# A change to a kernel

A Trainium2 kernel in Tile. Each change is traced through the code before it is run; then its result is given, and at the end why.

## The inputs

From the reference program:

~~~python
D_MODEL = 1024
BATCH = 1
SEQ = 256
DEPTH = 1
ATTN_HEADS = 8
ATTN_WIDTH = D_MODEL // 2
ATTN_HEAD_DIM = ATTN_WIDTH // ATTN_HEADS
MLSTM_HEADS = 4
MLSTM_WIDTH = D_MODEL - ATTN_WIDTH
MLSTM_HEAD_DIM = MLSTM_WIDTH // MLSTM_HEADS
IN_COLS = 3 * ATTN_WIDTH + 2 * MLSTM_WIDTH
CONV_WIDTH = 4
MLSTM_CHUNK = 64
MOBA_BLOCK = 256
MOBA_TOPK = 3
MOBA_QCHUNK = 32
D_FF = ((8 * D_MODEL // 3 + 127) // 128) * 128
N_MOD = 9
EPS = 1e-6
kernel_name = 'hymba_moba_mlstm_macaron_adaln'
_first_inputs = setup_inputs
_narrow_inputs = setup_inputs
~~~

The reference program's inputs, by name, type and shape:

~~~text
x: float32 [1, 256, 1024]
c: float32 [1, 1024]
w_ada: float32 [1, 1024, 9216]
b_ada: float32 [1, 9216]
ffn1_norm: float32 [1, 1024]
ffn1_w_gate: float32 [1, 1024, 2816]
ffn1_w_up: float32 [1, 1024, 2816]
ffn1_w_down: float32 [1, 2816, 1024]
mix_norm: float32 [1, 1024]
w_in: float32 [1, 1024, 2560]
conv_w: float32 [1, 4, 512]
conv_b: float32 [1, 512]
w_q_m: float32 [1, 4, 128, 128]
w_k_m: float32 [1, 4, 128, 128]
w_v_m: float32 [1, 4, 128, 128]
w_if: float32 [1, 1536, 8]
b_if: float32 [1, 8]
mlstm_norm: float32 [1, 512]
mlstm_skip: float32 [1, 512]
attn_norm: float32 [1, 512]
w_out: float32 [1, 1024, 1024]
ffn2_norm: float32 [1, 1024]
ffn2_w_gate: float32 [1, 1024, 2816]
ffn2_w_up: float32 [1, 1024, 2816]
ffn2_w_down: float32 [1, 2816, 1024]
final_norm: float32 [1024]
~~~

## The kernel

This version passes the check below.

~~~python
from contextlib import ExitStack
import numpy as np
import concourse.bass as bass
import concourse.tile as tile
from concourse import mybir
from concourse._compat import with_exitstack
from concourse.masks import make_identity
F32 = mybir.dt.float32
F32R = mybir.dt.float32r
BF16 = mybir.dt.bfloat16
AF = mybir.ActivationFunctionType
ALU = mybir.AluOpType
AX = mybir.AxisListType
P = 128
T = 256
D = 1024
ND = 8
NF = 22
W = T + 2
NH = 4
AH = 8
EPS = 1e-6
NEG = -1e30
C_BADA = 0
C_N1 = 72
C_N2 = 80
C_N3 = 88
C_NF = 96
C_CW = 104
C_CB = 120
C_MN = 124
C_SK = 128
C_AN = 132
C_BIF = 136
NSM = 137
TC = {"schedule_with_timeline_sim": True}
class Ordered:
    def __init__(self, tc, eng):
        self.tc, self.eng, self.on = tc, eng, False
    def __getattr__(self, name):
        f = getattr(self.eng, name)
        def call(*a, **k):
            r = f(*a, **k)
            return self.tc.keep_in_program_order(r) if self.on else r
        return call
@with_exitstack
def layer(ctx: ExitStack, tc: tile.TileContext, i, out: bass.AP):
    nc = tc.nc
    act, dve, pool, pe = (Ordered(tc, e) for e in (nc.scalar, nc.vector, nc.gpsimd, nc.tensor))
    sp = nc.sync
    def ordered(on):
        for e in (act, dve, pool, pe):
            e.on = on
    ordered(True)
    cst = ctx.enter_context(tc.tile_pool(name="cst", bufs=1))
    wp = ctx.enter_context(tc.tile_pool(name="wp", bufs=1))
    tmp = ctx.enter_context(tc.tile_pool(name="tmp", bufs=3))
    psp = ctx.enter_context(tc.tile_pool(name="psp", bufs=1, space=bass.MemoryType.PSUM))
    cnt = [0]
    def nm(s):
        cnt[0] += 1
        return f"{s}_{cnt[0]}"
    BANKS = {"b": 2, "m": 2, "a": 4}
    def bank(tag):
        return psp.tile([P, 512], F32, tag=tag, name=nm("ps" + tag), bufs=BANKS[tag])
    def t256(tag="t", dt=F32, bufs=2):
        return tmp.tile([P, T], dt, tag=tag, name=nm(tag), bufs=bufs)
    def as32(ap):
        return ap.bitcast(F32)
    def const(shape, dt, name):
        return cst.tile(shape, dt, tag=name, name=name)
    def dma(out, in_):
        return tc.keep_in_program_order(sp.dma_start(out, in_))
    def tables(name):
        tc.keep_in_program_order(act.preload_act_table_set(name))
    c_row = wp.tile([1, D], F32, tag="ada", name="c_row", bufs=3)
    x_sb = const([P, ND, T], F32, "x")
    sm = const([P, NSM], F32, "sm")
    dma(c_row, i["c"])
    dma(x_sb[:, 0:4], i["x"][:, 0:4])
    dma(x_sb[:, 4:8], i["x"][:, 4:8])
    dma(sm, i["small"])
    ones_m = const([P, P], F32, "ones_m")
    dve.memset(ones_m, 1.0 / D)
    eps_t = const([P, 1], F32, "eps")
    dve.memset(eps_t, EPS)
    tables("natural_log_exp_and_others")
    zeros = wp.tile([P, 512], F32, tag="prod", name="zeros", bufs=1)
    dve.memset(zeros, 0.0)
    ones_r = const([P, P], F32R, "ones_r")
    dve.tensor_scalar(ones_r, ones_m, float(D), None, ALU.mult)
    c_hl = wp.tile([P, D], F32R, tag="whi", name="c_hl", bufs=5)
    for k in range(2):
        dve.tensor_copy(c_hl[:, k * 512:(k + 1) * 512], zeros)
    c_bc = const([P, D], F32, "c_bc")
    sq = wp.tile([P, 2048], F32, tag="raw", name="sq", bufs=4).rearrange("p (d t) -> p d t", t=T)
    pw = bank("a")
    def warm(n):
        for _ in range(n):
            pe.matmul(pw[:, 0:P], ones_m, ones_m, start=True, stop=True)
    warm(9)
    act.activation(c_hl[0:1], c_row, AF.Copy)
    dve.tensor_tensor(c_hl[32:33], c_row, as32(c_hl[0:1]), ALU.subtract)
    pc = [bank("m") for _ in range(2)]
    for k in range(2):
        pe.matmul(pc[k], ones_r, c_hl[:, k * 512:(k + 1) * 512], start=True, stop=True)
    warm(2)
    act.activation(c_bc[:, 0:512], pc[0], AF.Copy)
    dve.tensor_tensor(sq[:, 0:4], x_sb[:, 0:4], x_sb[:, 0:4], ALU.mult)
    dve.tensor_tensor(sq[:, 0:2], sq[:, 0:2], sq[:, 2:4], ALU.add)
    act.activation(sq[:, 4:8], x_sb[:, 4:8], AF.Square)
    act.activation(c_bc[:, 512:1024], pc[1], AF.Copy)
    dve.tensor_tensor(sq[:, 4:6], sq[:, 4:6], sq[:, 6:8], ALU.add)
    ident = const([P, P], F32, "ident")
    make_identity(nc, ident)
    ident_b = const([P, P], BF16, "ident_b")
    make_identity(nc, ident_b)
    maskq = const([P, P], BF16, "maskq")
    pool.memset(maskq, 0.0)
    pool.affine_select(out=maskq, in_=maskq, compare_op=ALU.is_ge, fill=NEG, base=0,
                       pattern=[[-1, P]], channel_multiplier=1)
    maskt = const([P, T], F32, "maskt")
    pool.memset(maskt, 0.0)
    pool.affine_select(out=maskt, in_=maskt, compare_op=ALU.is_ge, fill=NEG, base=0,
                       pattern=[[1, T]], channel_multiplier=-1)
    ohc = const([P, NH, NH], F32, "ohc")
    pool.memset(ohc, 0.0)
    for h in range(NH):
        pool.memset(ohc[:, h, h:h + 1], 1.0)
    oh32 = const([36, NH, P], F32, "oh32")
    pool.memset(oh32, 0.0)
    for base in (0, 32):
        pool.affine_select(out=oh32, in_=oh32, compare_op=ALU.not_equal, fill=1.0, base=base,
                           pattern=[[1, NH], [0, P]], channel_multiplier=-1)
    ohr = const([36, NH, P], F32R, "ohr")
    dve.tensor_copy(ohr, oh32)
    SP = 1024
    chunks = [i["gu1"][n] for n in range(NF)]
    chunks += [i["dn1"][n] for n in range(11)]
    chunks += [i["wxm"][n] for n in range(2)]
    chunks += [i["wqk"][0], i["wqk"][1], i["wv"][0], i["wqk"][2], i["wqk"][3], i["wv"][1]]
    chunks += [i["wz"][n] for n in range(2)] + [i["wout"][n] for n in range(4)]
    chunks += [i["guA2"][n] for n in range(4)]
    chunks += [i["guB2"][n] for n in range(NF - 3)]
    chunks += [i["dn2"][n] for n in range(11)]
    raws, parts, used = [], [], [0]
    def raw_tile():
        return wp.tile([P, 2048], F32, tag="raw", name=nm("raw"), bufs=4)
    def load_to(n):
        while len(raws) <= min(n, len(chunks) - 1):
            src = chunks[len(raws)]
            n1 = src.shape[-1]
            raw = raw_tile()[:, 0:n1]
            cuts = 1 if len(raws) > 3 else 2
            for k in range(cuts):
                sl = slice(k * n1 // cuts, (k + 1) * n1 // cuts)
                dma(raw[:, sl], src[:, sl])
            raws.append(raw)
    def split_piece():
        if not parts or len(parts[-1]) * SP >= raws[len(parts) - 1].shape[-1]:
            parts.append([])
        raw, w = raws[len(parts) - 1], parts[-1]
        b = len(w) * SP
        m = min(SP, raw.shape[-1] - b)
        hi = wp.tile([P, SP], F32R, tag="whi", name=nm("whi"), bufs=5)
        lo = wp.tile([P, SP], F32R, tag="wlo", name=nm("wlo"), bufs=5)
        src = raw[:, b:b + m]
        act.activation(hi[:, 0:m], src, AF.Copy)
        dve.tensor_tensor(lo[:, 0:m], src, as32(hi[:, 0:m]), ALU.subtract)
        w.append((hi, lo))
    def split_to(n):
        n = min(n, len(chunks) - 1)
        while len(parts) <= n or len(parts[n]) * SP < raws[n].shape[-1]:
            split_piece()
    def weights(ahead=3):
        n = used[0]
        used[0] += 1
        load_to(n + ahead)
        split_to(n + 1)
        return parts[n]
    def part(w, b0, n):
        hi, lo = w[b0 // SP]
        b0 %= SP
        return hi[:, b0:b0 + n], lo[:, b0:b0 + n]
    def mm3(ps, w, b0, xh, xl, start, stop):
        hi, lo = part(w, b0, P)
        pe.matmul(ps, hi, xh, start=start, stop=False, skip_group_check=True)
        pe.matmul(ps, lo, xh, start=False, stop=False, skip_group_check=True)
        pe.matmul(ps, hi, xl, start=False, stop=stop, skip_group_check=True)
    mod = const([P, 72], F32, "mod")
    b1 = const([P, 72], F32, "b1")
    dve.tensor_scalar(b1, sm[:, 0:72], 1.0, None, ALU.add)
    gs = [const([P, ND], F32, f"gs{k}") for k in range(3)]
    sh = [const([P, ND], F32, f"sh{k}") for k in range(3)]
    gt = [const([P, ND], F32, f"gt{k}") for k in range(3)]
    NCOL = [C_N1, C_N2, C_N3]
    def ada(col, on_pool=False):
        t = wp.tile([P, D], F32, tag="ada", name=nm("ada"), bufs=3)
        dma(t, i["ada"][col])
        junk = wp.tile([P, D], BF16, tag="junk", name=nm("junk"), bufs=1)
        dve.scalar_tensor_tensor(junk, t, 1.0, c_bc, ALU.mult, ALU.mult,
                                 accum_out=mod[:, col:col + 1])
    def ada_gate_fin(k):
        s0 = 24 * k + 16
        dve.tensor_tensor(gt[k], mod[:, s0:s0 + 8], b1[:, s0:s0 + 8], ALU.add)
        if k != 1:
            dve.tensor_scalar(gt[k], gt[k], 0.5, None, ALU.mult)
    def scale_fin(k, a=0, b=ND, eng=dve):
        s0 = 24 * k + 8
        if b - a == 1:
            eng.tensor_scalar(gs[k][:, a:b], mod[:, s0 + a:s0 + b], b1[:, s0 + a:s0 + b],
                              sm[:, NCOL[k] + a:NCOL[k] + b], ALU.add, ALU.mult)
            return
        t = tmp.tile([P, ND], F32, tag="fin", name=nm("fin"), bufs=2)
        dve.tensor_tensor(t[:, a:b], mod[:, s0 + a:s0 + b], b1[:, s0 + a:s0 + b], ALU.add)
        dve.tensor_tensor(gs[k][:, a:b], t[:, a:b], sm[:, NCOL[k] + a:NCOL[k] + b], ALU.mult)
    def shift_fin(k, a=0, b=ND, eng=dve):
        s0 = 24 * k
        eng.tensor_tensor(sh[k][:, a:b], mod[:, s0 + a:s0 + b], sm[:, s0 + a:s0 + b], ALU.add)
    def ada_jobs(col, fin):
        r = [lambda on, c=c: ada(col + c, on) for c in range(8)]
        last = r[7]
        r[7] = lambda on: (last(on), fin())
        return r
    def scale_jobs(k):
        return ada_jobs(24 * k + 8, lambda: scale_fin(k))
    def shift_jobs(k):
        return ada_jobs(24 * k, lambda: shift_fin(k))
    def gate_jobs(k):
        return ada_jobs(24 * k + 16, lambda: ada_gate_fin(k))
    def newton(r0, v, shape, tag, eps=EPS):
        q = tmp.tile(shape, F32, tag="nw" + tag, name=nm("nw"), bufs=1)
        dve.scalar_tensor_tensor(q, r0, -0.5, r0, ALU.mult, ALU.mult)
        dve.scalar_tensor_tensor(q, v, eps, q, ALU.add, ALU.mult)
        dve.scalar_tensor_tensor(r0, q, 1.5, r0, ALU.add, ALU.mult)
    def rstd_of(parts, ones=None, tag="m", pre=True, mid=None):
        ps = bank(tag)[:, 0:T]
        for n, s in enumerate(parts):
            pe.matmul(ps, ones_m if ones is None else ones, s, start=(n == 0), stop=(n == len(parts) - 1))
        r = t256("rr", bufs=2)
        l = t256("rl", bufs=1)
        if pre:
            tables("natural_log_exp_and_others")
        act.activation(l, ps, AF.Ln, bias=eps_t)
        act.activation(r, l, AF.Exp, scale=-0.5)
        if mid:
            mid()
        newton(r, ps, [P, T], "x")
        return r
    hh = const([P, ND, W], F32R, "hh")
    hl = const([P, ND, W], F32R, "hl")
    def norm_whole(k, d, r):
        t = const([P, T], F32, "h_whole")
        dve.scalar_tensor_tensor(t, x_sb[:, d], gs[k][:, d:d + 1], r, ALU.mult, ALU.mult)
        act.activation(t, t, AF.Identity, bias=sh[k][:, d:d + 1])
        return t
    def norm_h(k, d, r):
        t = t256("ht", bufs=3)
        dve.scalar_tensor_tensor(t, x_sb[:, d], gs[k][:, d:d + 1], r, ALU.mult, ALU.mult)
        act.activation(hh[:, d, 0:T], t, AF.Identity, bias=sh[k][:, d:d + 1])
        dve.scalar_tensor_tensor(hl[:, d, 0:T], t, sh[k][:, d:d + 1], as32(hh[:, d, 0:T]), ALU.add, ALU.subtract)
    def pre_h(k, d):
        act.activation(hh[:, d, 0:T], x_sb[:, d], AF.Copy, scale=gs[k][:, d:d + 1])
        dve.scalar_tensor_tensor(hl[:, d, 0:T], x_sb[:, d], gs[k][:, d:d + 1], as32(hh[:, d, 0:T]),
                                 ALU.mult, ALU.subtract)
    def pre_shift(k):
        for c in range(2):
            act.activation(hh[:, :, T + c], sh[k], AF.Copy)
            dve.tensor_tensor(hl[:, :, T + c], sh[k], as32(hh[:, :, T + c]), ALU.subtract)
    def hilo(hi, lo, src):
        act.activation(hi, src, AF.Copy)
        dve.tensor_tensor(lo, src, as32(hi), ALU.subtract)
    acc = const([P, T], F32, "acc")
    def add_sq(d, eng):
        s = t256("sq", bufs=3)
        act.activation(s, x_sb[:, d], AF.Square)
        if d == 0:
            eng.tensor_copy(acc, s)
        elif d < ND - 1:
            eng.tensor_tensor(acc, acc, s, ALU.add)
        return s
    def residual(d, ps, g, k):
        dve.scalar_tensor_tensor(x_sb[:, d], ps, g[:, d:d + 1], x_sb[:, d], ALU.mult, ALU.add)
        if k is None:
            s = add_sq(d, pool)
            pool.tensor_scalar(fin_u[0][:, d], x_sb[:, d], sm[:, C_NF + d:C_NF + d + 1], None, ALU.mult)
            return s
        if d == ND - 1:
            s = add_sq(d, pool)
            pre_h(k, d)
        else:
            pre_h(k, d)
            s = add_sq(d, pool)
        return s
    fin_u = [None]
    def finish(gh, gl, ft, g, u):
        s = t256("sl")
        act.activation(s, g, AF.Silu)
        m = t256("gm")
        dve.tensor_tensor(m, s, u, ALU.mult)
        hilo(gh[:, ft], gl[:, ft], m)
    def finish_pre(gh, gl, ft, g, u, r):
        c = tmp.tile([P, 1], F32, tag="col", name=nm("col"), bufs=3)
        act.activation(c, g[:, T:T + 1], AF.Copy)
        t = t256("ht", bufs=3)
        dve.tensor_tensor(t, r, g[:, 0:T], ALU.mult)
        s = t256("sl")
        act.activation(s, t, AF.Silu, bias=c)
        t2 = t256("ht", bufs=3)
        dve.tensor_tensor(t2, r, u[:, 0:T], ALU.mult)
        m = t256("gm")
        dve.scalar_tensor_tensor(m, t2, u[:, T:T + 1], s, ALU.add, ALU.mult)
        hilo(gh[:, ft], gl[:, ft], m)
    ring = ["b", "m", "a", "a", "b", "m", "a", "a"]
    def ffn(k, nxt):
        nfa = 3
        with tc.tile_pool(name=f"g{k}", bufs=1) as gp:
            g2 = gp.tile([P, NF, 2, T], F32R, name=f"g2{k}")
            gh, gl = g2[:, :, 0], g2[:, :, 1]
            if k == 0:
                half = gp.tile([P, 8, 2 * T], F32, name="half")
                def adas(d):
                    ada(d, d > 0)
                    ada(8 + d)
                def fins(d):
                    scale_fin(0, d, d + 1)
                    shift_fin(0, d, d + 1)
                    norm_h(0, d, r1)
                def first(w, ps, x):
                    for ft in range(8):
                        for g in range(2):
                            pe.matmul(ps[ft][:, g * T:(g + 1) * T], w[:, (ft * 2 + g) * P:(ft * 2 + g + 1) * P], x,
                                      start=(g == 0), stop=False, skip_group_check=True)
                def outer(w, ps, d, stop, done=None):
                    for ft in range(8):
                        for g in range(2):
                            mm3(ps[ft][:, g * T:(g + 1) * T], w, (ft * 2 + g) * P, hh[:, d, 0:T], hl[:, d, 0:T],
                                start=False, stop=stop)
                        if done:
                            done(ft)
                def inner(w, f2, pb, d0, stop):
                    for d in range(4):
                        for g in range(2):
                            mm3(pb[:, g * T:(g + 1) * T], w, ((f2 * 4 + d) * 2 + g) * P, hh[:, d0 + d, 0:T],
                                hl[:, d0 + d, 0:T], start=(d == 0 and g == 0), stop=(stop and d == 3))
                def keep(ft):
                    if ft % 2:
                        act.activation(half[:, ft], ps[ft], AF.Copy)
                    else:
                        dve.tensor_copy(half[:, ft], ps[ft])
                ps = [bank(t) for t in ring]
                r1 = rstd_of([sq[:, d] for d in (0, 1, 4, 5)], pre=False,
                             mid=lambda: (warm(16), ada(8), ada(0), load_to(0), scale_fin(0, 0, 1, pool),
                                         shift_fin(0, 0, 1, pool)))
                h0 = norm_whole(0, 0, r1)
                parts.append([raws[0][:, k * SP:(k + 1) * SP] for k in range(2)])
                used[0] += 1
                for d in range(4):
                    ordered(d == 0)
                    if d < 3:
                        adas(d + 1)
                        load_to(d + 1)
                        fins(d + 1)
                        split_to(d + 1)
                        w = parts[d]
                        used[0] += d > 0
                    else:
                        w = weights()
                    if d == 0:
                        first(raws[0], ps, h0)
                    else:
                        outer(w, ps, d, False, keep if d == 3 else None)
                    if d == 1:
                        hilo(hh[:, 0, 0:T], hl[:, 0, 0:T], h0)
                ps = [bank(t) for t in ring]
                for j in range(4):
                    w = weights()
                    adas(4 + j)
                    fins(4 + j)
                    for f2 in range(2):
                        inner(w, f2, ps[2 * j + f2], 0, False)
                for d in range(4, 8):
                    w = weights()
                    if d > 5:
                        side(1, 0)
                    outer(w, ps, d, d == 7)
                late = [lambda ft=ft, pb=pb: finish(gh, gl, 8 + ft, pb[:, 0:T], pb[:, T:2 * T])
                        for ft, pb in enumerate(ps)]
                for j in range(4):
                    late.pop(0)()
                    late.pop(0)()
                    w = weights()
                    side(1, 1)
                    for f2 in range(2):
                        ft = 2 * j + f2
                        pb = bank(ring[ft])
                        inner(w, f2, pb, 4, True)
                        o = half[:, ft]
                        dve.tensor_tensor(o, o, pb, ALU.add)
                        finish(gh, gl, ft, o[:, 0:T], o[:, T:2 * T])
                late = []
                nfa = 16
            else:
                ps = [bank(t) for t in ("b", "b", "a", "a", "a", "a")]
                for d in range(ND):
                    if d % 2 == 0:
                        w = weights()
                    for n in range(6):
                        mm3(ps[n][:, 0:W], w, (d % 2 * 6 + n) * P, hh[:, d], hl[:, d],
                            start=(d == 0), stop=(d == ND - 1))
                    if d == 3:
                        r = rstd_of([acc, nxt_sq[0]])
                late = [lambda ft=ft: finish_pre(gh, gl, ft, ps[2 * ft], ps[2 * ft + 1], r) for ft in range(3)]
            for ft in range(nfa, NF):
                if late:
                    late.pop(0)()
                w = weights()
                if late:
                    late.pop(0)()
                side(*QF[k])
                if k == 0:
                    pb = bank(ring[ft % 8])
                    for d in range(ND):
                        for g in range(2):
                            mm3(pb[:, g * T:(g + 1) * T], w, (d * 2 + g) * P, hh[:, d, 0:T], hl[:, d, 0:T],
                                start=(d == 0 and g == 0), stop=(d == ND - 1))
                    finish(gh, gl, ft, pb[:, 0:T], pb[:, T:2 * T])
                else:
                    pb = [bank("maba"[ft % 4 - 3]) for g in range(2)]
                    for g in range(2):
                        for d in range(ND):
                            mm3(pb[g][:, 0:W], w, (g * ND + d) * P, hh[:, d], hl[:, d],
                                start=(d == 0), stop=(d == ND - 1))
                    finish_pre(gh, gl, ft, pb[0], pb[1], r)
            tables("natural_log_exp_and_others")
            w, rest = None, []
            for d in range(ND):
                pd = bank(ring[d % 8])
                for ft in range(NF):
                    b = d * NF + ft
                    if b % 16 == 0:
                        w = weights()
                        side(*QD[k][b // 16 % 2])
                    hi, lo = part(w, (b % 16) * P, P)
                    pe.matmul(pd, hi, g2[:, ft], start=(ft == 0), stop=(ft == NF - 1), skip_group_check=True)
                    rest.append(lambda lo=lo, ft=ft, pd=pd: pe.matmul(
                        pd[:, 0:T], lo, gh[:, ft], start=False, stop=(ft == NF - 1), skip_group_check=True))
                    while rest and (ft < NF - 4 or ft == NF - 1):
                        rest.pop(0)()
                dve.scalar_tensor_tensor(x_sb[:, d], pd[:, T:2 * T], gt[k][:, d:d + 1], x_sb[:, d], ALU.mult, ALU.add)
                nxt_sq[0] = residual(d, pd[:, 0:T], gt[k], nxt)
                if d == 6 and nxt is not None:
                    pre_shift(nxt)
    nxt_sq = [None]
    QF, QD, jobs = ((1,), (), (0,)), (((1,), (1, 0)), ((), ()), ((), ())), []
    def side(*on):
        for o in on:
            if jobs:
                jobs.pop(0)(o)
    jobs += scale_jobs(1) + gate_jobs(0) + shift_jobs(1) + gate_jobs(1) + scale_jobs(2) + shift_jobs(2)
    ffn(0, 1)
    px = [bank("a") for _ in range(4)]
    for c in range(2):
        w = weights()
        side(1)
        for d4 in range(4):
            d = c * 4 + d4
            for h in range(NH):
                mm3(px[h][:, 0:W], w, d4 * 512 + h * P, hh[:, d], hl[:, d], start=(d == 0), stop=(d == 7))
            if d == 0:
                r = rstd_of([acc, nxt_sq[0]], pre=False)
    with tc.tile_pool(name="mix", bufs=1) as mp:
        mixer(tc, nc, i, mp, locals())
    with tc.tile_pool(name="fin", bufs=1) as fp:
        u = fin_u[0] = fp.tile([P, ND, T], F32, name="u_out")
        jobs += gate_jobs(2)
        ffn(2, None)
        r = rstd_of([acc, nxt_sq[0]], pre=False)
        r2 = r.unsqueeze(1).to_broadcast([P, 2, T])
        for d in range(0, ND, 2):
            dve.tensor_tensor(u[:, d:d + 2], u[:, d:d + 2], r2, ALU.mult)
            (sp, nc.scalar)[d // 2 % 2].dma_start(out[:, d:d + 2], u[:, d:d + 2])
def mixer(tc, nc, i, mp, L):
    act, dve, pool, pe, sp = L["act"], L["dve"], L["pool"], L["pe"], L["sp"]
    nm, bank, t256, as32, dma = L["nm"], L["bank"], L["t256"], L["as32"], L["dma"]
    weights, part, mm3, hilo = L["weights"], L["part"], L["mm3"], L["hilo"]
    sm, hh, hl, tmp, eps_t = L["sm"], L["hh"], L["hl"], L["tmp"], L["eps_t"]
    residual, newton, rstd_of, tables = L["residual"], L["newton"], L["rstd_of"], L["tables"]
    ident, ident_b, maskq, maskt, ohc, ohr = (L[k] for k in ("ident", "ident_b", "maskq", "maskt", "ohc", "ohr"))
    nxt_sq, r, px, acc2 = L["nxt_sq"], L["r"], L["px"], L["acc"]
    side, jobs = L["side"], L["jobs"]
    def mt(shape, name, dt=F32, tag=None, bufs=1):
        return mp.tile(shape, dt, name=nm(name), tag=tag or name, bufs=bufs)
    def tiles(*done):
        w = weights()
        for g in range(2):
            pb = bank("b")
            for d in range(8):
                mm3(pb[:, 0:W], w, (g * 8 + d) * P, hh[:, d], hl[:, d], start=(d == 0), stop=(d == 7))
            done[g](pb)
            yield
    def shifted(dst):
        def done(pb):
            col = tmp.tile([P, 1], F32, tag="col", name=nm("col"), bufs=3)
            act.activation(col, pb[:, T:T + 1], AF.Copy)
            t = t256("ht", bufs=3)
            dve.tensor_tensor(t, r, pb[:, 0:T], ALU.mult)
            act.activation(dst, t, AF.Identity, bias=col)
        return done
    ones_h = mt([P, P], "ones_h")
    pool.memset(ones_h, 2.0 / D)
    wTv = L["raw_tile"]()
    dma(wTv, i["wm"])
    wT = wTv[:, 0:1536].rearrange("p (n e) -> p n e", e=P)
    wv0 = wTv[:, 1536:2048].rearrange("p (n e) -> p n e", e=P)
    wif = tmp.tile([P, 12, 40], F32, tag="wif", name="wif", bufs=1)
    dma(wif, i["wif"])
    wfold = mt([P, 1344], "wfold", tag="cn")
    wg = wfold[:, 0:320].rearrange("p (n c) -> p n c", c=40)
    wqk = wfold[:, 320:832].rearrange("p (n c) -> p n c", c=P)
    wv = wfold[:, 832:1344].rearrange("p (n c) -> p n c", c=P)
    def fold():
        pg = bank("a")
        for h in range(NH):
            pe.matmul(pg[:, h * 40:(h + 1) * 40], wT[:, h], wif[:, h * 3], start=(h == 0), stop=False,
                      skip_group_check=True)
            pe.matmul(pg[:, h * 40:(h + 1) * 40], wT[:, 4 + h], wif[:, h * 3 + 1], start=False, stop=True,
                      skip_group_check=True)
            pe.matmul(pg[:, 160 + h * 40:160 + (h + 1) * 40], wT[:, 8 + h], wif[:, h * 3 + 2], start=False,
                      stop=True, skip_group_check=True)
        act.activation(wfold[:, 0:320], pg[:, 0:320], AF.Copy)
        pqk = bank("a")
        for h in range(NH):
            pe.matmul(pqk[:, h * P:(h + 1) * P], wT[:, h], wT[:, 4 + h], start=(h == 0), stop=(h == NH - 1),
                      skip_group_check=True)
        act.activation(wfold[:, 320:832], pqk, AF.Copy, scale=float(P) ** -0.5)
        vmean = mt([P, NH], "vmean")
        dve.tensor_reduce(vmean, wv0, AX.X, ALU.add)
        dve.tensor_scalar(vmean, vmean, 1.0 / P, None, ALU.mult)
        for h in range(NH):
            dve.tensor_scalar(wv[:, h], wv0[:, h], vmean[:, h:h + 1], None, ALU.subtract)
    xm = mt([P, NH, T + 3], "xm", tag="A")
    dve.memset(xm[:, :, 0:3], 0.0)
    xc = mt([P, NH, T], "xc")
    def conv(h):
        col = tmp.tile([P, 1], F32, tag="col", name=nm("col"), bufs=3)
        act.activation(col, px[h][:, T:T + 1], AF.Copy)
        t = t256("ht", bufs=3)
        dve.tensor_tensor(t, r, px[h][:, 0:T], ALU.mult)
        act.activation(xm[:, h, 3:T + 3], t, AF.Identity, bias=col)
        cv = t256("gm")
        cw = C_CW + h * 4
        pool.tensor_scalar(cv, xm[:, h, 0:T], sm[:, cw:cw + 1], sm[:, C_CB + h:C_CB + h + 1], ALU.mult, ALU.add)
        for k in range(1, 4):
            dve.scalar_tensor_tensor(cv, xm[:, h, k:k + T], sm[:, cw + k:cw + k + 1], cv, ALU.mult, ALU.add)
        act.activation(xc[:, h], cv, AF.Silu)
    vm = mt([P, 2, NH, P], "vm")
    def m_values():
        for s in range(2):
            pv = bank("m")
            for h in range(NH):
                pe.matmul(pv[:, h * P:(h + 1) * P], xm[:, h, 3 + s * P:3 + (s + 1) * P], wv[:, h],
                          start=(h == 0), stop=(h == NH - 1), skip_group_check=True)
            act.activation(vm[:, s], pv, AF.Copy)
    qk = mt([P, NH, T], "qk")
    def m_queries():
        for h2 in range(2):
            pq = bank("m")
            for h in (2 * h2, 2 * h2 + 1):
                pe.matmul(pq[:, h % 2 * T:(h % 2 + 1) * T], wqk[:, h], xc[:, h], start=(h % 2 == 0), stop=True,
                          skip_group_check=True)
            act.activation(qk[:, 2 * h2:2 * h2 + 2], pq, AF.Copy)
    rows = mt([36, T], "rows", F32R)
    dve.tensor_scalar(rows, maskt[0:36], 0.0, None, ALU.mult)
    def spread(src):
        act.activation(rows[0:4], src, AF.Copy)
        dve.tensor_tensor(rows[32:36], src, as32(rows[0:4]), ALU.subtract)
    st = {}
    lneps = mt([NH, 1], "lneps")
    pool.memset(lneps, float(np.log(EPS)))
    def gates():
        pgt = bank("m")
        for h in range(NH):
            pe.matmul(pgt[0:40, 0:T], wg[:, 4 + h], xm[:, h, 3:T + 3], start=(h == 0), stop=False,
                      skip_group_check=True)
            pe.matmul(pgt[0:40, 0:T], wg[:, h], xc[:, h], start=False, stop=(h == NH - 1), skip_group_check=True)
        bi, bf = sm[0:4, C_BIF:C_BIF + 1], sm[32:36, C_BIF:C_BIF + 1]
        ee = mt([NH, T], "ee", tag="R2")
        act.activation(ee, pgt[32:36, 0:T], AF.Abs, bias=bf)
        tables("natural_log_exp_and_others")
        act.activation(ee, ee, AF.Exp, scale=-1.0)
        gf = mt([NH, T], "gf", tag="R1")
        dve.tensor_scalar(gf, pgt[32:36, 0:T], bf, 0.0, ALU.add, ALU.min)
        lg = mt([NH, T], "lg", tag="R4")
        act.activation(lg, ee, AF.Ln, bias=1.0)
        u1 = mt([NH, T], "u1", tag="R3")
        dve.tensor_scalar(u1, ee, 1.0, -1.0, ALU.add, ALU.add)
        dve.tensor_tensor(u1, u1, ee, ALU.subtract)
        dve.tensor_tensor(gf, gf, u1, ALU.add)
        dve.tensor_tensor(gf, gf, lg, ALU.subtract)
        F = mt([NH, T], "F", tag="R2")
        dve.tensor_tensor_scan(F, gf, gf, 0.0, ALU.add, ALU.bypass)
        na = st["na"] = mt([NH, T], "na", tag="R3")
        dve.scalar_tensor_tensor(na, F, bi, pgt[0:4, 0:T], ALU.subtract, ALU.subtract)
        nM = mt([NH, T], "nM", tag="R4")
        dve.tensor_tensor_scan(nM, na, na, 0.0, ALU.min, ALU.bypass)
        spread(nM)
        em = st["em"] = mt([NH, T], "em", tag="R1")
        dve.tensor_tensor(em, nM, F, ALU.subtract)
        act.activation(em, em, AF.Exp, scale=2.0, bias=lneps)
        dve.tensor_scalar(em, em, 1e-30, 1e30, ALU.max, ALU.min)
    nac = mt([P, 8], "nac")
    wE = [mt([P, 384], f"wE{h}") for h in range(NH)]
    def decays():
        na = st["na"]
        pa = bank("m")
        for s in range(2):
            pe.matmul(pa[:, s * 4:s * 4 + 4], na[:, s * P:(s + 1) * P], ident[0:4, 0:4], start=(s == 0),
                      stop=(s == 1), skip_group_check=True)
        dve.tensor_copy(nac, pa[:, 0:8])
        for h2 in range(2):
            pM = bank("m")
            for h in (2 * h2, 2 * h2 + 1):
                pe.matmul(pM[:, h % 2 * T:(h % 2 + 1) * T], ohr[:, h], rows, start=(h % 2 == 0), stop=True,
                          skip_group_check=True)
            for h in (2 * h2, 2 * h2 + 1):
                for s in range(2):
                    n = T - s * P
                    dve.scalar_tensor_tensor(wE[h][:, s * T:s * T + n],
                                             pM[:, h % 2 * T + s * P:(h % 2 + 1) * T],
                                             nac[:, s * 4 + h:s * 4 + h + 1], maskt[:, 0:n], ALU.subtract, ALU.min)
                act.activation(wE[h], wE[h], AF.Exp)
    cn = mt([P, NH, T], "cn")
    def m_scores(h):
        pS = bank("m")
        pe.matmul(pS[:, 0:T], xc[:, h, 0:P], qk[:, h], start=True, stop=False, skip_group_check=True)
        pe.matmul(pS[:, T:384], xc[:, h, P:T], qk[:, h, P:T], start=False, stop=True, skip_group_check=True)
        dve.tensor_tensor(wE[h], wE[h], pS[:, 0:384], ALU.mult)
    def m_sums(h):
        if h == 0:
            st["prow"] = bank("a")
        prow = st["prow"]
        pn = bank("b" if h == 3 else "m")
        pe.matmul(pn[:, 0:T], vm[:, 0, h], wE[h][:, 0:T], start=True, stop=False, skip_group_check=True)
        pe.matmul(pn[:, P:T], vm[:, 1, h], wE[h][:, T:384], start=False, stop=True, skip_group_check=True)
        pe.matmul(prow[0:4, 0:T], ohc[:, h], wE[h][:, 0:T], start=(h == 0), stop=False, skip_group_check=True)
        pe.matmul(prow[0:4, P:T], ohc[:, h], wE[h][:, T:384], start=False, stop=(h == NH - 1),
                  skip_group_check=True)
        act.activation(cn[:, h], pn[:, 0:T], AF.Copy)
        s = st["sq", h] = t256("sq", bufs=3)
        act.activation(s, cn[:, h], AF.Square)
    def m_vars(h):
        pe.matmul(st["prow"][0:4, T:2 * T], ohc[:, h], st["sq", h], start=False, stop=(h == NH - 1),
                  skip_group_check=True)
    def m_factors():
        prow, em = st["prow"], st["em"]
        dd = mt([NH, T], "dd", tag="R2")
        act.activation(dd, prow[0:4, 0:T], AF.Square, scale=EPS ** 0.5)
        dve.tensor_tensor(dd, dd, em, ALU.max)
        vv = mt([NH, T], "vv", tag="R3")
        dve.scalar_tensor_tensor(vv, prow[0:4, T:2 * T], 1.0 / P, dd, ALU.mult, ALU.add)
        rs = mt([NH, T], "rs", tag="R1")
        act.activation(rs, vv, AF.Ln)
        act.activation(rs, rs, AF.Exp, scale=-0.5)
        newton(rs, vv, [NH, T], "r", 0.0)
        spread(rs)
    mix0 = [mt([P, T], name, F32R) for name in ("mix0h", "mix0l")]
    def mix(k):
        return mix0 if k == 0 else (hh[:, k, 0:T], hl[:, k, 0:T])
    zs = mt([P, NH, T], "zs")
    def z_silu(h2):
        z2 = zs[:, 2 * h2:2 * h2 + 2]
        tc.keep_in_program_order(act.activation(z2, z2, AF.Silu))
    def m_out_pre(h):
        dve.scalar_tensor_tensor(cn[:, h], cn[:, h], sm[:, C_MN + h:C_MN + h + 1], zs[:, h], ALU.mult, ALU.mult)
        pool.tensor_tensor(xc[:, h], xc[:, h], zs[:, h], ALU.mult)
    def m_spread():
        st["pb"] = [bank("b") for _ in range(2)]
        for h in range(NH):
            pe.matmul(st["pb"][h // 2][:, h % 2 * T:(h % 2 + 1) * T], ohr[:, h], rows, start=(h % 2 == 0), stop=True,
                      skip_group_check=True)
    def m_out(h):
        t1 = t256("ht", bufs=3)
        dve.tensor_tensor(t1, cn[:, h], st["pb"][h // 2][:, h % 2 * T:(h % 2 + 1) * T], ALU.mult)
        dve.tensor_tensor(t1, t1, xc[:, h], ALU.add)
        hilo(*mix(4 + h), t1)
    sc = 64 ** -0.5
    va = mt([P, 2, 512], "va")
    oa = mt([P, 4, T + 3], "oa", tag="A")
    def queries(j):
        qa, ka = st["qk", j] = mt([P, T], "qa", bufs=2), mt([P, T], "ka", bufs=2)
        return tiles(shifted(qa), shifted(ka))
    def scores(j):
        qa, ka = st["qk", j]
        ps = [bank("a"), bank("a")]
        for e in range(2):
            rw = slice(e * 64, e * 64 + 64)
            pe.matmul(ps[e][:, 0:P], qa[rw, 0:P], ka[rw, 0:P], start=True, stop=False,
                      skip_group_check=True)
            pe.matmul(ps[e][:, P:384], qa[rw, P:T], ka[rw], start=False, stop=False,
                      skip_group_check=True)
        for e in range(2):
            pe.matmul(ps[e][:, 0:P], ident_b, maskq, start=False, stop=True, skip_group_check=True)
            pe.matmul(ps[e][:, T:384], ident_b, maskq, start=False, stop=True, skip_group_check=True)
        mx = tmp.tile([P, 4], F32, tag="mx", name=nm("mx"), bufs=2)
        for e in range(2):
            dve.tensor_reduce(mx[:, e:e + 1], ps[e][:, 0:P], AX.X, ALU.max, negate=True)
            dve.tensor_reduce(mx[:, 2 + e:3 + e], ps[e][:, P:384], AX.X, ALU.max, negate=True)
        dve.tensor_scalar(mx, mx, sc, None, ALU.mult)
        pr = st["pr", j] = mt([P, 2, 384], "pr", bufs=2)
        su = tmp.tile([P, 4], F32, tag="su", name=nm("su"), bufs=2)
        ri = tmp.tile([P, 4], F32, tag="ri", name=nm("ri"), bufs=2)
        for e in range(2):
            act.activation(pr[:, e, 0:P], ps[e][:, 0:P], AF.Exp, bias=mx[:, e:e + 1], scale=sc,
                           accum_out=su[:, e:e + 1])
            act.activation(pr[:, e, P:384], ps[e][:, P:384], AF.Exp, bias=mx[:, 2 + e:3 + e], scale=sc,
                           accum_out=su[:, 2 + e:3 + e])
        dve.reciprocal(ri, su)
        for e in range(2):
            dve.tensor_scalar(pr[:, e, 0:P], pr[:, e, 0:P], ri[:, e:e + 1], None, ALU.mult)
            dve.tensor_scalar(pr[:, e, P:384], pr[:, e, P:384], ri[:, 2 + e:3 + e], None, ALU.mult)
    def values(c):
        v = [t256("gm"), t256("gm")]
        yield from tiles(shifted(v[0]), shifted(v[1]))
        pt = bank("a")
        for s in range(2):
            for g in range(2):
                pe.transpose(pt[:, (s * 2 + g) * P:(s * 2 + g + 1) * P], v[g][:, s * P:(s + 1) * P], ident)
        act.activation(va[:, :, c * T:(c + 1) * T], pt.rearrange("p (s c) -> p s c", s=2), AF.Copy)
        yield
    def turn(j):
        for e in range(2):
            pt = bank("a")
            for b in range(3):
                pe.transpose(pt[:, b * P:(b + 1) * P], st["pr", j][:, e, b * P:(b + 1) * P], ident)
            pT = st["pT", j, e] = mt([P, 384], "pT", tag=f"pT{e}", bufs=2)
            act.activation(pT, pt[:, 0:384], AF.Copy)
    def weigh(j):
        po = bank("a")
        for e in range(2):
            pT = st["pT", j, e]
            rw = slice(e * 64, e * 64 + 64)
            vs = slice(j * P + e * 64, j * P + e * 64 + 64)
            pe.matmul(po[rw, 0:T], va[:, 0, vs], pT[:, 0:T], start=True, stop=False, skip_group_check=True)
            pe.matmul(po[rw, P:T], va[:, 1, vs], pT[:, T:384], start=False, stop=True, skip_group_check=True)
        act.activation(oa[:, j, 0:T], po[:, 0:T], AF.Copy)
        s = st["osq"] = t256("sq", bufs=3)
        act.activation(s, oa[:, j, 0:T], AF.Square)
        if j == 0:
            pool.tensor_copy(acc2, s)
        elif j < 3:
            pool.tensor_tensor(acc2, acc2, s, ALU.add)
    def a_out():
        r2 = rstd_of([acc2, st["osq"]], ones_h, "a", pre=False)
        for j in range(4):
            o = oa[:, j, 0:T]
            dve.scalar_tensor_tensor(o, o, sm[:, C_AN + j:C_AN + j + 1], r2, ALU.mult, ALU.mult)
            if j == 0:
                hilo(*mix(0), o)
    side(1, 0)
    g = queries(0)
    conv(0)
    next(g)
    conv(1)
    next(g)
    fold()
    side(1, 0)
    g = queries(1)
    conv(2)
    next(g)
    conv(3)
    next(g)
    g0 = values(0)
    side(0, 1)
    next(g0)
    gates()
    next(g0)
    scores(0)
    m_queries()
    g = queries(2)
    side(0, 1)
    next(g)
    next(g0)
    m_values()
    decays()
    next(g)
    scores(1)
    turn(0)
    g = queries(3)
    side(0, 1)
    next(g)
    weigh(0)
    m_scores(0)
    m_scores(1)
    next(g)
    turn(1)
    scores(2)
    m_scores(2)
    g0 = values(1)
    side(0, 1)
    next(g0)
    weigh(1)
    scores(3)
    m_sums(0)
    next(g0)
    turn(2)
    m_scores(3)
    m_sums(1)
    g = tiles(shifted(zs[:, 0]), shifted(zs[:, 1]))
    side(1)
    next(g)
    next(g0)
    turn(3)
    weigh(2)
    for e in (pe, act, dve):
        e.on = True
    weigh(3)
    m_sums(2)
    m_vars(0)
    a_out()
    next(g)
    act.on = dve.on = False
    m_sums(3)
    m_vars(1)
    m_vars(2)
    for h in range(NH):
        act.activation(xc[:, h], xc[:, h], AF.Copy, scale=sm[:, C_SK + h:C_SK + h + 1])
    g = tiles(shifted(zs[:, 2]), shifted(zs[:, 3]))
    side(1)
    next(g)
    m_vars(3)
    m_factors()
    z_silu(0)
    next(g)
    z_silu(1)
    for h in range(NH):
        m_out_pre(h)
    for j in range(1, 4):
        hilo(*mix(j), oa[:, j, 0:T])
    po = [bank(t) for t in ("m", "m", "a", "a")]
    for c in range(4):
        w = weights()
        pe.on = c < 2
        for k2 in range(2):
            k = c * 2 + k2
            for d in range(8):
                mm3(po[d // 2][:, (d % 2) * T:(d % 2 + 1) * T], w, (k2 * 8 + d) * P, *mix(k),
                    start=(c == 0 and k2 == 0 and d % 2 == 0), stop=(c == 3 and k2 == 1))
                if (k, d) == (2, 7):
                    m_spread()
                    for h in range(NH):
                        m_out(h)
    side(*[0] * len(jobs))
    L["pre_shift"](2)
    for d in range(8):
        nxt_sq[0] = residual(d, po[d // 2][:, (d % 2) * T:(d % 2 + 1) * T], L["gt"][1], 2)
def _pack(a):
    f = np.float32
    def c(x):
        return np.ascontiguousarray(x)
    def cols(v):
        return v.reshape(-1, P).T
    r = {}
    r["x"] = c(a["x"][0].T.reshape(ND, P, T).transpose(1, 0, 2))
    r["c"] = c(a["c"].reshape(1, D))
    r["ada"] = c(a["w_ada"][0].T.reshape(72, P, D))
    sm = np.zeros((P, NSM), f)
    sm[:, 0:72] = cols(a["b_ada"][0])
    sm[:, C_N1:C_N1 + 8] = cols(a["ffn1_norm"][0])
    sm[:, C_N2:C_N2 + 8] = cols(a["mix_norm"][0])
    sm[:, C_N3:C_N3 + 8] = cols(a["ffn2_norm"][0])
    sm[:, C_NF:C_NF + 8] = cols(a["final_norm"])
    sm[:, C_CW:C_CW + 16] = a["conv_w"][0].reshape(4, NH, P).transpose(2, 1, 0).reshape(P, 16)
    sm[:, C_CB:C_CB + 4] = cols(a["conv_b"][0])
    sm[:, C_MN:C_MN + 4] = cols(a["mlstm_norm"][0])
    sm[:, C_SK:C_SK + 4] = cols(a["mlstm_skip"][0])
    sm[:, C_AN:C_AN + 4] = cols(a["attn_norm"][0])
    sm[0:4, C_BIF] = a["b_if"][0][0:4]
    sm[32:36, C_BIF] = a["b_if"][0][4:8]
    r["small"] = sm
    for n, k in (("1", "ffn1"), ("2", "ffn2")):
        gu = np.stack([a[f"{k}_w_gate"][0], a[f"{k}_w_up"][0]])
        gu = gu.reshape(2, ND, P, NF, P).transpose(2, 1, 3, 0, 4)
        whole = gu.transpose(2, 0, 1, 3, 4).reshape(NF, P, 2048)
        if n == "1":
            def outer(d, f):
                return [gu[:, k, f:f + 8].reshape(P, 2048) for k in range(d, d + 4)]
            def inner(d, f):
                return [gu[:, d:d + 4, k:k + 2].transpose(0, 2, 1, 3, 4).reshape(P, 2048) for k in range(f, f + 8, 2)]
            r["gu1"] = c(np.stack(outer(0, 0) + inner(0, 8) + outer(4, 8) + inner(4, 0) + list(whole[16:])))
        else:
            r["guA2"] = c(gu[:, :, 0:3].reshape(P, 4, 2, 768).transpose(1, 0, 2, 3).reshape(4, P, 1536))
            r["guB2"] = c(whole.reshape(NF, P, ND, 2, P)[3:].transpose(0, 1, 3, 2, 4).reshape(NF - 3, P, 2048))
        dn = a[f"{k}_w_down"][0].reshape(NF, P, ND, P).transpose(2, 0, 1, 3)
        r["dn" + n] = c(dn.reshape(11, 16, P, P).transpose(0, 2, 1, 3).reshape(11, P, 2048))
    wi = a["w_in"][0].reshape(ND, P, 20, P)
    def kouter(w):
        return c(w.reshape(2, 4, P, 512).transpose(0, 2, 1, 3).reshape(2, P, 2048))
    def columns(*tiles):
        return [wi[:, :, [k, l]].transpose(1, 2, 0, 3).reshape(P, 2048) for k, l in tiles]
    r["wqk"] = c(np.stack(columns((0, 4), (1, 5), (2, 6), (3, 7))))
    r["wv"] = c(np.stack(columns((8, 9), (10, 11))))
    r["wxm"] = kouter(wi[:, :, 12:16])
    r["wz"] = c(np.stack(columns((16, 17), (18, 19))))
    r["wout"] = c(a["w_out"][0].reshape(4, 2, P, D).transpose(0, 2, 1, 3).reshape(4, P, 2048))
    q, k, v = a["w_q_m"][0], a["w_k_m"][0], a["w_v_m"][0]
    wm = np.concatenate([q.transpose(0, 2, 1), k.transpose(0, 2, 1), v.transpose(0, 2, 1)])
    r["wm"] = c(np.concatenate([wm, v]).transpose(1, 0, 2).reshape(P, 2048))
    wif = np.zeros((P, 12, 40), f)
    w = a["w_if"][0].reshape(12, P, 8).transpose(1, 0, 2)
    wif[:, :, 0:4] = w[:, :, 0:4]
    wif[:, :, 32:36] = w[:, :, 4:8]
    r["wif"] = wif
    return r
def kernel(**inputs):
    import concourse.bacc as bacc
    from concourse.bass_utils import run_bass_kernel_spmd
    arrays = _pack({k: np.asarray(v) for k, v in inputs.items()})
    nc = bacc.Bacc("TRN2", target_bir_lowering=False, num_devices=1)
    ins = {k: nc.dram_tensor("in_" + k, v.shape, mybir.dt.from_np(v.dtype), kind="ExternalInput").ap()
           for k, v in arrays.items()}
    out = nc.dram_tensor("out", (P, ND, T), F32, kind="ExternalOutput").ap()
    with tile.TileContext(nc, **TC) as tc:
        layer(tc, ins, out)
    r = run_bass_kernel_spmd(nc, [{"in_" + k: v for k, v in arrays.items()}], core_ids=[0])
    o = r.results[0]["out"]
    return np.ascontiguousarray(o.transpose(2, 1, 0).reshape(1, T, D))
~~~

## The check

Each version is built for the chip and then run in the instruction-level simulator with its race detector on. The run must end, and the outputs must be finite and agree with the reference within bounds. A version can fail by a data race, a semaphore race, a deadlock, NaN or inf, wrong values, a read of memory that it has not written, or a refusal by the build. The simulator fills memory that was never written with NaN and refuses most reads of bytes that still belong to an earlier tile. Tile gives a tile its slot at its first write; tiles of one tag take their slots in the order in which the code first writes them, while other ready work may be reordered; a deadlock over slots is found when the kernel is built.

## Change 1, to the kernel above

~~~diff
--- before.py
+++ after.py
@@ -105,11 +105,13 @@
     for k in range(2):
         pe.matmul(pc[k], ones_r, c_hl[:, k * 512:(k + 1) * 512], start=True, stop=True)
     warm(2)
-    act.activation(c_bc[:, 0:512], pc[0], AF.Copy)
+    for k in range(2):
+        act.activation(c_bc[:, k * 512:(k + 1) * 512], pc[k], AF.Copy)
     dve.tensor_tensor(sq[:, 0:4], x_sb[:, 0:4], x_sb[:, 0:4], ALU.mult)
     dve.tensor_tensor(sq[:, 0:2], sq[:, 0:2], sq[:, 2:4], ALU.add)
     act.activation(sq[:, 4:8], x_sb[:, 4:8], AF.Square)
-    act.activation(c_bc[:, 512:1024], pc[1], AF.Copy)
+    b1 = const([P, 72], F32, "b1")
+    dve.tensor_scalar(b1, sm[:, 0:72], 1.0, None, ALU.add)
     dve.tensor_tensor(sq[:, 4:6], sq[:, 4:6], sq[:, 6:8], ALU.add)
     ident = const([P, P], F32, "ident")
     make_identity(nc, ident)
@@ -133,7 +135,6 @@
         pool.affine_select(out=oh32, in_=oh32, compare_op=ALU.not_equal, fill=1.0, base=base,
                            pattern=[[1, NH], [0, P]], channel_multiplier=-1)
     ohr = const([36, NH, P], F32R, "ohr")
-    dve.tensor_copy(ohr, oh32)
     SP = 1024
     chunks = [i["gu1"][n] for n in range(NF)]
     chunks += [i["dn1"][n] for n in range(11)]
@@ -188,8 +189,6 @@
         pe.matmul(ps, lo, xh, start=False, stop=False, skip_group_check=True)
         pe.matmul(ps, hi, xl, start=False, stop=stop, skip_group_check=True)
     mod = const([P, 72], F32, "mod")
-    b1 = const([P, 72], F32, "b1")
-    dve.tensor_scalar(b1, sm[:, 0:72], 1.0, None, ALU.add)
     gs = [const([P, ND], F32, f"gs{k}") for k in range(3)]
     sh = [const([P, ND], F32, f"sh{k}") for k in range(3)]
     gt = [const([P, ND], F32, f"gt{k}") for k in range(3)]
@@ -356,7 +355,7 @@
                 parts.append([raws[0][:, k * SP:(k + 1) * SP] for k in range(2)])
                 used[0] += 1
                 for d in range(4):
-                    ordered(d == 0)
+                    ordered(d < 3)
                     if d < 3:
                         adas(d + 1)
                         load_to(d + 1)
@@ -372,6 +371,7 @@
                         outer(w, ps, d, False, keep if d == 3 else None)
                     if d == 1:
                         hilo(hh[:, 0, 0:T], hl[:, 0, 0:T], h0)
+                        act.activation(ohr, oh32, AF.Copy)
                 ps = [bank(t) for t in ring]
                 for j in range(4):
                     w = weights()
@@ -381,24 +381,22 @@
                         inner(w, f2, ps[2 * j + f2], 0, False)
                 for d in range(4, 8):
                     w = weights()
-                    if d > 5:
-                        side(1, 0)
+                    side(1)
                     outer(w, ps, d, d == 7)
-                late = [lambda ft=ft, pb=pb: finish(gh, gl, 8 + ft, pb[:, 0:T], pb[:, T:2 * T])
-                        for ft, pb in enumerate(ps)]
+                late = [lambda ft=ft: finish(gh, gl, 8 + ft, ps[ft][:, 0:T], ps[ft][:, T:2 * T])
+                        for ft in (2, 3, 6, 7, 0, 1, 4, 5)]
                 for j in range(4):
-                    late.pop(0)()
-                    late.pop(0)()
+                    if j < 2:
+                        late.pop(0)()
+                        late.pop(0)()
                     w = weights()
-                    side(1, 1)
                     for f2 in range(2):
                         ft = 2 * j + f2
-                        pb = bank(ring[ft])
+                        pb = bank("a")
                         inner(w, f2, pb, 4, True)
                         o = half[:, ft]
                         dve.tensor_tensor(o, o, pb, ALU.add)
                         finish(gh, gl, ft, o[:, 0:T], o[:, T:2 * T])
-                late = []
                 nfa = 16
             else:
                 ps = [bank(t) for t in ("b", "b", "a", "a", "a", "a")]
@@ -417,9 +415,10 @@
                 w = weights()
                 if late:
                     late.pop(0)()
-                side(*QF[k])
+                if k or ft > 17:
+                    side(*QF[k])
                 if k == 0:
-                    pb = bank(ring[ft % 8])
+                    pb = bank("aaaabm"[ft - 16])
                     for d in range(ND):
                         for g in range(2):
                             mm3(pb[:, g * T:(g + 1) * T], w, (d * 2 + g) * P, hh[:, d, 0:T], hl[:, d, 0:T],
@@ -457,12 +456,12 @@
         for o in on:
             if jobs:
                 jobs.pop(0)(o)
-    jobs += scale_jobs(1) + gate_jobs(0) + shift_jobs(1) + gate_jobs(1) + scale_jobs(2) + shift_jobs(2)
+    jobs += gate_jobs(0) + scale_jobs(1) + shift_jobs(1) + gate_jobs(1) + scale_jobs(2) + shift_jobs(2)
     ffn(0, 1)
     px = [bank("a") for _ in range(4)]
     for c in range(2):
         w = weights()
-        side(1)
+        side(1, 0)
         for d4 in range(4):
             d = c * 4 + d4
             for h in range(NH):
@@ -807,7 +806,7 @@
     m_scores(3)
     m_sums(1)
     g = tiles(shifted(zs[:, 0]), shifted(zs[:, 1]))
-    side(1)
+    side(1, 0, 0)
     next(g)
     next(g0)
     turn(3)
@@ -840,6 +839,7 @@
     po = [bank(t) for t in ("m", "m", "a", "a")]
     for c in range(4):
         w = weights()
+        side(0)
         pe.on = c < 2
         for k2 in range(2):
             k = c * 2 + k2
~~~

### Trace

1. Hunks in order.
- a. Both `c_bc` copies from `pc[0]`, `pc[1]` (tag "m") are now adjacent on ACT; `b1` moves up.
- b. The DVE copy `ohr` ← `oh32` is removed.
- c. The old `b1` lines are removed.
- d. `ordered(d < 3)`: program order is kept for d = 0, 1, 2.
- e. `act.activation(ohr, oh32, AF.Copy)` at d == 1.
- f. `side(1)` per d in 4..7; `late` order (2,3,6,7,0,1,4,5); pops only for j < 2; `side(1, 1)` and `late = []` removed; inner banks all "a".
- g. `side` only for ft > 17 when k == 0; banks `"aaaabm"`.
- h. `jobs` order: gate 0 comes before scale 1.
- i–k. `side` counts before and inside the mixer.

2. Hunks a, c. `b1` reads `sm[:, 0:72]`, written by `dma(sm, i["small"])` earlier in the text. Its first reader is `scale_fin(0, 0, 1, pool)`, later. The `c_bc` copies follow both `pc` matmuls, and `ada` reads `c_bc` later. Closed.

3. Hunks b, e. ACT reads `oh32` (36 partitions, SBUF), which the pool memset and selects write beforehand, and writes F32R SBUF, the same operand form as `act.activation(hi[:, 0:m], src, AF.Copy)`. `ohr` is first read in `decays()`, inside the mixer, after `ffn(0, 1)`. Its ACT neighbours are the `hilo` copy of `h0` before it and the d = 2 `norm_h` after it; neither feeds `oh32`.

4. Hunk d. Does in-order issue cause a slot cycle? In each trip the text is `adas`, `load_to`, `fins`, `split_to`, then the matmuls. "whi" has 5 slots: chunk 1 takes 2, chunk 2 takes 2, chunk 3 takes 2 in trip d = 2. The sixth tile needs a slot from `c_hl` or chunk 1, whose readers (`pc` matmuls, `outer` at d = 1) are earlier in the text. "raw" has 4 slots: `sq` and raws 0–2. raws[3], loaded at d = 2, takes the slot of `sq`, last read in `rstd_of`. Every release precedes its reuse.

5. Hunk f, PSUM. The second `ps` follows `ring`: "b" = 0, 4; "m" = 1, 5; "a" = 2, 3, 6, 7, so all 8 banks are held.
- j = 0 pops 2, 3, which frees two "a" banks, then takes two "a" (ft 0, 1). Each is freed by `dve.tensor_tensor(o, o, pb, ALU.add)`.
- j = 1 pops 6, 7 and takes two more.
- j = 2, 3 reuse the banks of ft 0–3.
`late` keeps 0, 1, 4, 5. ft = 16 pops 0, 1 and ft = 17 pops 4, 5. Banks for ft 16–19 are "a", ft 20 is "b", ft 21 is "m", both freed by ft 17. The lambdas read `ps` late, but for k == 0 `ps` is not rebound after the second allocation. All eight `finish` calls (g2 8–15) run before the down projection. No cycle and no missing write.

6. Job counts inside `ffn(0, 1)`. There are 48 jobs. New indices: gate0 1–8, scale1 9–16, shift1 17–24, gate1 25–32, scale2 33–40, shift2 41–48. The finalizer runs with the eighth job of each group.
- d 4..7: 4 jobs (the old code also ran 4). Total 4.
- j loop: 0 jobs (old: 8).
- ft 18–21 with `QF[0] = (1,)`: 4 jobs (old: 6). Total 8, so `ada_gate_fin(0)` writes `gt[0]` at ft = 21, before the down loop reads `gt[k][:, d:d + 1]`.

In the old code 18 jobs had run by this point, which covered scale1 and gate0. Now only gate0 is covered.

7. The down loop. `side(*QD[0][b // 16 % 2])` runs at b = 0, 16, …, 160, giving 1 job for even b//16 and 2 for odd. Totals: b=0: 9; 16: 11; 32: 12; 48: 14; 64: 15; 80: 17; 96: 18; 112: 20; 128: 21; 144: 23; 160: 24.

Here b = 22d + ft, so d = 0 ends at b = 21, d = 1 at 43, d = 2 at 65, d = 3 at 87, d = 6 at 153.

Who writes `gs[1]` before its first read? The only writer is `scale_fin(1)`, via `dve.tensor_tensor(gs[k][:, a:b], t[:, a:b], ...)`, attached to job 16. Job 16 runs at b = 80, during d = 3.

After d = 0 (11 jobs), `residual(d, pd[:, 0:T], gt[k], nxt)` with `nxt = 1` calls `pre_h(1, 0)`: `act.activation(hh[:, d, 0:T], x_sb[:, d], AF.Copy, scale=gs[k][:, d:d + 1])`. This reads `gs[1][:, 0:1]` five jobs before its write. The DVE line that follows reads it too, and so do d = 1 and d = 2. `gs[1]` is a `const` with its own tag `gs1` and no earlier writer. The later write stands after these reads in the text, so no dependency makes the reads wait for it. The read is of unwritten memory on every schedule.

8. The same question for `sh[1]`. `if d == 6 and nxt is not None: pre_shift(nxt)` reads all of `sh[k]` after b = 153, at 23 jobs. `shift_fin(1)` is job 24, at b = 160, in d = 7. This is a second unwritten read. In the old code, job 24 ran at b = 48 (18 + 1 + 2 + 1 + 2).

9. Mixer counts. Entering with 24 jobs, the `px` loop adds 4 (28). The mixer adds 2, 2, 2, 2, 2, 2 (40), then `side(1, 0, 0)` (43), `side(1)` (44), and four `side(0)` (48).
- `gt[1]` is written at job 32 and read by the final `residual`.
- `gs[2]` is written at job 40.
- `sh[2]` is written at job 48, at c = 3, before `L["pre_shift"](2)`.

These reads are covered. `gate_jobs(2)` drains through `QF[2]` over ft 3–10, because `k` is truthy.

10. Weighing. Steps 2–5 and 9 close. Two faults are certain: `gs[1][:, 0:1]` in step 7 and `sh[1]` in step 8, with step 7 met first. The access is a read of a tile that has no write yet, so it has no slot of its own under the first-write rule. If the read goes through, NaN would enter `hh`/`hl` and reach the output. A refusal at build is also possible; the Trainium skill does not say how such a read is handled there. The first event is the unwritten read itself in `pre_h(1, 0)`, so the forecast is a read of unwritten memory.

Verdict before the run: it reads memory that it has not written, or goes out of bounds (chance of passing: 2 in 100).

### Result

The version read memory that it had not written, or went out of bounds.

~~~text
RuntimeError: Attempt to read data for sbuf tensor sh1_154 (id: 29) accessed memory that's uninitialized
~~~

## Trying a fix

Step 8 found this fault: the message's `sh1_154` is `sh[1]`, read by `pre_shift(1)` before job 24. Step 7's `gs[1]` read is the same slip; its instructions wait for residuals, so `pre_shift`, waiting for neither, likely ran first. The repair tried here supplies 16 jobs by b = 16 and 24 before `pre_shift`.

~~~diff
--- before.py
+++ after.py
@@ -452,5 +452,5 @@
                     pre_shift(nxt)
     nxt_sq = [None]
-    QF, QD, jobs = ((1,), (), (0,)), (((1,), (1, 0)), ((), ()), ((), ())), []
+    QF, QD, jobs = ((1, 0, 1), (), (0,)), (((1,), (1, 0)), ((), ()), ((), ())), []
     def side(*on):
         for o in on:
~~~

Trips ft 18 to 21 now run 12 jobs, so 16 are done before the down loop: `gt[0]` and `gs[1]` are written. Job 24 comes at b = 80, in d = 3, ahead of `pre_shift(1)`. The down loop ends at 32 jobs, and later `side` calls only finish sooner. The risk is three "ada" loads per trip on 3 slots, or a fault hidden in the reordered banks; the unordered DVE should release those slots. Chance of passing: 86 in 100.

The patched version passed the check.

The patched version passed, though it was not run on a chip. The patch cures the fault: `gs[1]` and `sh[1]` are written before their readers. No run tested either read alone. It gives up part of the deferral. The queue is empty before `side(1, 0, 0)`, so that call, the later `side(1)` and the four `side(0)` calls do nothing. Adding jobs in the d = 4 to 7 trips would be another place.

## Why change 1 failed

The rule comes from the code: a reader of a tile that a deferred job finalizes must stand after that job. In the original kernel, 18 jobs preceded the down loop, so `scale_fin(1)` had already run, and job 24, with `shift_fin(1)`, ran at b = 48. The same rule covers the reads of `gs[1]` in `pre_h(1, 0)`.

A chip would be harmed: stale SBUF bytes would enter columns `T + c` of `hh` and `hl` and the mixer's shifts, and columns `0:T` for d = 0, 1 and 2 would be scaled by such bytes of `gs[1]`.

The trace in hindsight. The trace ranked the wrong read first. It rested the outcome on `gs[1]` in step 7, while the run stopped on the read found in step 8. The counts of steps 6 to 8 recount correctly. Step 10 is false in "The first event is the unwritten read itself in `pre_h(1, 0)`". Ordering is off after `ordered(d < 3)` at d = 3, so text order likely did not decide which read ran first. The result also settles a doubt of step 10: the build accepted the kernel, and the simulator refused the read.

To carry over. When a change removes or moves calls that drain a queue of deferred jobs, or reorders the queue, count the jobs done at each reader of a tile that a job finalizes, and confirm that the writing job stands earlier in the text for every such tile.
